# A change to a kernel

A Trainium2 kernel in raw Bass. Each change is traced through the code before it is run; then its result is given, and at the end why.

## The inputs

From the reference program:

~~~python
D_MODEL = 1024
BATCH = 1
SEQ = 256
DEPTH = 2
GRID_W = 64
CTX_LEN = 256
HEAD_DIM = 64
ROPE_THETA = 10000.0
Q_BLOCK = 128
MLA_HEADS = 8
MLA_Q_RANK = 256
MLA_KV_RANK = 128
MLA_NOPE = 64
MLA_ROPE = 32
MLA_V = 64
SWA_HEADS = 8
SWA_KV_HEADS = 2
SWA_GROUP = SWA_HEADS // SWA_KV_HEADS
WINDOW = 128
DIFF_HEADS = D_MODEL // (2 * HEAD_DIM)
D_FF = 2816
ALPHA = (2 * DEPTH) ** 0.25
BETA = (8 * DEPTH) ** -0.25
LN_EPS = 1e-5
RMS_EPS = 1e-6
NEG_INF = -1e30
N_EVEN = (DEPTH + 1) // 2
N_ODD = DEPTH // 2
EVEN_Q_SIZES = (MLA_Q_RANK, SWA_HEADS * HEAD_DIM)
EVEN_KV_SIZES = (MLA_KV_RANK, MLA_ROPE, SWA_KV_HEADS * HEAD_DIM, SWA_KV_HEADS * HEAD_DIM)
EVEN_Q_COLS = sum(EVEN_Q_SIZES)
EVEN_IN = EVEN_Q_COLS + sum(EVEN_KV_SIZES)
EVEN_OUT = MLA_HEADS * MLA_V + SWA_HEADS * HEAD_DIM
DIFF_QK_COLS = DIFF_HEADS * 2 * HEAD_DIM
ODD_IN = 3 * DIFF_QK_COLS
ODD_OUT = DIFF_HEADS * 2 * HEAD_DIM
DEPTH_2 = 1
D_MIX = 2 * D_MODEL
D_SSD = D_MIX // 2
D_SC = D_MIX - D_SSD
CHUNK = 128
def setup_inputs(seed=0):
    out = dict(first_inputs(seed))
    for name, value in second_inputs(seed + 1).items():
        if name != "x":
            out[name + "_2"] = value
    return out
def setup_inputs(seed=0):
    import zlib
    import numpy as np
    out = dict(_drawn_inputs(seed))
    spreads = {}
    factors = {'b_mod': 4.126,
     'ffn_conv_b': 6.977,
     'mla_q_norm': 8.0,
     'mla_w_qb': 3.184,
     'mla_kv_norm': 8.0,
     'swa_sink': 8.0,
     'diff_lam_q1': 3.116,
     'diff_lam_k2': 5.614,
     'diff_subln_g': 35.689,
     'sc_norm_2': 3.288,
     'norm_ffn_2': 2.896,
     'router_group_b_2': 33.216,
     'router_expert_b_2': 3.875,
     'norm_final_2': 22.785}
    for name, (base, spread) in spreads.items():
        noise = np.random.default_rng([zlib.crc32(name.encode()), seed]).standard_normal(out[name].shape)
        drawn = base * np.exp(spread * noise) if base else spread * noise
        out[name] = __import__('jax').numpy.asarray(drawn.astype(out[name].dtype))
    for name, factor in factors.items():
        out[name] = (out[name] * factor).astype(out[name].dtype)
    return out
~~~

## The kernel

This version passes the check below. Parts that the changes do not touch are left out, as marked.

~~~python
import math
from contextlib import ExitStack, nullcontext
import numpy as np
import concourse.bass as bass
from concourse import mybir
F32 = mybir.dt.float32
F32R = mybir.dt.float32r
ALU = mybir.AluOpType
ACT = mybir.ActivationFunctionType
AX = mybir.AxisListType
D = 1024
F = 2816
NF = F // 128
S = 256
NT = 272
# ... lines 16 to 21 left out
SLOTS = 3
SLOT = 2048
# ... lines 24 to 29 stand in the diff
TILES = (1, 0, 3, 2)
def vec_layout():
    at, n = {}, 0
# ... lines 33 to 41 left out
        at[name] = (n, cols)
# ... lines 43 to 45 left out
    at, n = {}, 0
# ... lines 47 to 52 left out
        at[name] = (n, cols)
# ... lines 54 to 74 left out
    at, n = const_layout()
# ... lines 76 to 118 left out
FIRST_TILES = ((0, 128, "kept.qa", 0), (128, 128, "kept.qa", 1), (256, 128, "kept.kv"), (320, 96, "kept.kr"),
               (416, 128, "kept.ks"), (544, 128, "kept.vs"))
FIRST = 672
def chunk_plan():
# ... lines 123 to 141 left out
    p += ffn_plan(1)
    p += [(("win", i), 2048) for i in range(24)]
# ... lines 144 to 152 stand in the diff
def ffn_plan(l):
    p = []
# ... lines 155 to 164 left out
def pack_k(w):
    k, m = w.shape
    return w.reshape(k // 128, 128, m).transpose(1, 0, 2).reshape(128, -1)
def host_chunk(x, key):
    kind = key[0]
# ... lines 170 to 202 left out
    if kind == "win":
        w = x["w_in_2"][0]
        bch = w[:, 3088:].reshape(D, 3, 8, 128).transpose(0, 2, 1, 3).reshape(D, 3072)
        i = key[1]
        return pack_k(w[:, 256 * i:256 * i + 256] if i < 12 else bch[:, 256 * (i - 12):256 * (i - 12) + 256])
    if kind == "wout":
        half, i = key[1:]
        return pack_k(x["w_out_2"][0][1024 * half:1024 * half + 1024, 256 * i:256 * i + 256])
    if kind in ("eg", "eu"):
# ... lines 212 to 218 stand in the diff
        for s in range(2):
            a[32 * j + s, 2 * j + s] = 1.0
# ... lines 221 to 230 left out
    at, n = vec_layout()
# ... lines 232 to 269 left out
    def up(self, name, *key):
        signal = name.split(".")[0]
        assert self.home.setdefault(signal, self.engine) == self.engine, name
        n = self.count[signal] = self.count.get(signal, 0) + 1
        assert self.value.setdefault((name,) + key, n) == n, (name, key)
        return (self.final[signal] if self.final else None), 1
    def at(self, name, *key):
        if not self.final:
            return None, 1
        return self.final[name.split(".")[0]], self.value[(name,) + key]
class Banks:
    def __init__(self):
        self.of = {}
        self.begin()
    def begin(self):
        self.order, self.freed = list(range(8)), {}
    def take(self, *key):
        self.of[key] = self.order.pop(0)
        return self.of[key], self.freed.get(self.of[key])
    def give(self, bank, *mark):
        self.order.append(bank)
        self.freed[bank] = mark
class Count:
    def step(self, *args, **kw):
        return self
    def If_ne(self, *args):
        return nullcontext()
# ... lines 297 to 300 left out
    dma_start = wait_ge = then_inc = reg_load = alloc_register = step
def build(nc, wts, xin, meta, vecs, conds, csts, out):
    vat, nv = vec_layout()
    cat, ncst = const_layout()
    plan = chunk_plan()
    index = {key: n for n, (key, _) in enumerate(plan)}
    with ExitStack() as ctx:
        sb = lambda name, shape: ctx.enter_context(nc.sbuf_tensor(name, shape, F32))
        sem = lambda name: ctx.enter_context(nc.semaphore(name))
        X = sb("X", [128, 8, 512])
        XF = X.rearrange("p a b -> p (a b)")
        base = nc.sbuf_base - 4 * 8 * 512
        mrow = sb("mrow", [128, 512])
        assert nc.sbuf_base == base + 4 * (8 * 512 + 512)
        late_x = nc.alloc_sbuf_tensor_at("late_x", [128, 4096 - 8 * NT + 512], F32, offset=base + 4 * 8 * NT)
        base = nc.sbuf_base
        ring = sb("ring", [128, SLOTS * SLOT])
        WH, WL = (ctx.enter_context(nc.sbuf_tensor(n, [128, SPLITS * SLOT], F32R)) for n in ("WH", "WL"))
        HH, HL = (ctx.enter_context(nc.sbuf_tensor(n, [128, 16 * NT], F32R)) for n in ("HH", "HL"))
        deep_size = (SLOTS + 2 * SPLITS) * SLOT + 32 * NT
        assert nc.sbuf_base == base + 4 * deep_size
        deep = nc.alloc_sbuf_tensor_at("deep", [128, deep_size], F32, offset=base)
# ... lines 323 to 328 stand in the diff
        vec = sb("vec", [128, nv])
        modv = [sb(f"modv{l}", [128, 48, 2]) for l in range(2)]
# ... lines 331 to 336 left out
        flag = ctx.enter_context(nc.sbuf_tensor("flag", [128, 1], mybir.dt.int32))
        sides = ctx.enter_context(nc.sbuf_tensor("sides", [128, 2 * NP], mybir.dt.int32))
        ps = ctx.enter_context(nc.psum_tensor("ps", [128, 8, 512], F32))
        s_w = [sem(f"s_w{i}") for i in range(SLOTS + 5)]
        s_v, s_c, s_m, s_cd, s_out, s_over = (
# ... lines 342 to 347 stand in the diff
        def V(name, i=0, n=1):
            return vec[:, vat[name][0] + i:vat[name][0] + i + n]
        def C(name, n=None):
            return cst[:, cat[name][0]:cat[name][0] + (n or cat[name][1])]
        def B(*key):
            return ps[:, banks.of[key], :]
# ... lines 354 to 384 left out
        turn, chunk_of_turn = [], []
# ... lines 386 to 400 left out
        def act_high(e, n, ahead=3):
# ... lines 402 to 409 left out
        def dve_low(e, n, ahead=2):
# ... lines 411 to 418 left out
        def weights(e, n):
# ... lines 420 to 424 left out
        def pe_warm(e, b, n, x):
            for _ in range(n):
                e.matmul(ps[:, b, :], x[:, 0:128], x[:, 0:512], start=True, stop=True)
# ... lines 428 to 431 left out
        def two_tiles(e, n, w, o, x, name, by_k, arrive=None):
            order = [(m, k) for k in range(8) for m in range(2)] if by_k else [(m, k) for m in range(2) for k in range(8)]
# ... lines 434 to 438 left out
                    t.then_inc(*(up("used", n) if m else up("tile", *name)))
# ... lines 440 to 448 left out
                        t.then_inc(*(up("used", cs[0]) if m else up("tile", *names[0])))
# ... lines 450 to 458 left out
                t.then_inc(*(up("used", cs[1]) if m else up("tile", *names[1])))
# ... lines 460 to 684 left out
        def pe_out_pair(e, key, src, arrive, n, tag):
            c = index[key + (0,)]
            bs = [bank(e, "out", key, m) for m in range(2)]
# ... lines 688 to 690 left out
        def pe_out(e, key, nk, src, arrive, n, mt_per, l, tag, mean=True, pair=False):
# ... lines 692 to 706 left out
                    t.then_inc(*(up("used", c) if m == mt_per - 1 else up("tile", *key, j)))
# ... lines 708 to 736 left out
        def act_out(e, key, mt_per, tag=None):
# ... lines 738 to 751 left out
                    e.wait_ge(*(at("used", c) if m == mt_per - 1 else at("tile", *key, j)))
# ... lines 753 to 773 left out
        def pe_ffn(e, F_):
            l, n = F_.l, F_.n
            H = parts(8, n)
            for half in range(2):
                if half == 0:
                    bs = [(bank(e, "gate", l, f), bank(e, "up", l, f)) for f in range(2)]
# ... lines 780 to 849 left out
                    e.tensor_tensor(F_.SG[:, z, :], F_.SG[:, z, :], B("up", l, f)[:, 0:n],
                                    ALU.mult).then_inc(*up("gated", l, f))
# ... lines 852 to 923 left out
        def pe_inputs(e):
# ... lines 925 to 927 left out
            bs = [bank(e, *name) for _, _, *name in FIRST_TILES]
# ... lines 929 to 975 left out
        def pe_tiles(e, c, tiles, ends=True, n=512):
# ... lines 977 to 982 left out
                t.then_inc(*(up("used", c) if ends and x == len(tiles) - 1 else up("tile", *name)))
# ... lines 984 to 1030 left out
            done = [at("used", index["abk", 3]) if name[0] == "kept.vs" else at("tile", *name) for _, _, *name in FIRST_TILES]
# ... lines 1032 to 1219 left out
        def pe_scores(e, j):
            kind, p, lat, qt = UNITS[j]
            bs = [bank(e, "scores", j, s) for s in range(2)]
# ... lines 1223 to 1391 left out
                    t.then_inc(*(up("used", n) if c else up("tile", "vd", i)))
# ... lines 1393 to 1414 left out
                    act_keep(e, Kd[:, h, :], 128, ("kept.kd", h), at("used", c) if m else at("tile", "kept.kd", h))
# ... lines 1416 to 1421 left out
                    e.wait_ge(*(at("used", n) if c else at("tile", "vd", i)))
# ... lines 1423 to 1429 left out
                    act_keep(e, Qd[:, h, :], 128, ("kept.qd", h), at("used", c) if m else at("tile", "kept.qd", h), 256)
# ... lines 1431 to 1700 left out
            t.then_inc(*(up("used", c) if m else up("tile", *name)))
        def win_done(f):
            c = index["win", f // 2]
            return at("used", c) if f % 2 else at("tile", "win", f)
        def pe_win(e):
            bank(e, "stat", "mix")
            bs = [[bank(e, "win", 2 * i + m) for m in range(2)] for i in range(2)]
# ... lines 1708 to 2009 left out
        def pe_head_out(e, h):
# ... lines 2011 to 2014 left out
            pair = (h - 1, h)
# ... lines 2016 to 2147 left out
                    t.then_inc(*(up("used", c) if m else up("tile", "wout", half, i)))
# ... lines 2149 to 2191 left out
        def act_wout(e):
            for half in (1, 0):
                for i in range(4):
                    act_high(e, index["wout", half, i])
                    if half:
                        if i == 0:
                            act_last_tiles(e)
                        for x in (2 * i, 2 * i + 1):
                            e.wait_ge(*at("ys_unit", x))
                            e.activation(YP[0][:, x, :], YS[:, x, :], ACT.Copy).then_inc(*up("ys_high", x))
# ... lines 2202 to 2205 left out
        def dve_wout(e):
            for half in (1, 0):
                for i in range(4):
# ... lines 2209 to 2212 left out
                    for m in range(2):
                        j = 2 * i + m
                        e.wait_ge(*(at("used", c) if m else at("tile", "wout", half, i)))
                        e.tensor_tensor(R[:, j, :], R[:, j, :], B("wout", half, j)[:, 0:NT],
                                        ALU.add).then_inc(*up("mixed", half, j))
# ... lines 2218 to 2226 left out
        UT = tuple(PARTS[:, a:a + 3072].rearrange("p (c f) -> p c f", c=3) for a in (0, 3072))
        SLOTP = PARTS[:, 6144:7680].rearrange("p (z c s) -> p z c s", z=2, c=3)
        PF = SLOTP.bitcast(F32)
# ... lines 2230 to 2237 stand in the diff
            a = tail[:, top[0]:top[0] + n]
            top[0] += n
# ... lines 2240 to 2245 left out
        UM, HT2 = late(8, NT), late(512)
# ... lines 2247 to 2250 left out
        masks, place, past = late(64), late(3, 16), late(3, 16)
        mask = masks[:, 0:48].rearrange("p (c x) -> p c x", c=3)
        slot_at, slot_b, pair_weight = late(3, 8), late(3, 8), late(3, 8)
        limit, more, CW = late(16), late(16), late(8)
        gm, ex, gs, w1, w2, group_ranked = (col[:, i, :] for i in range(6))
        SGE = deep[:, 13 * SLOT:13 * SLOT + 512]
        OTHER = deep[:, 12 * SLOT:13 * SLOT], late_x[:, 0:SLOT]
        UB8 = {"mix": UB, "ffn": UM}
        over_g = arena[:, 0:4 * NT].rearrange("p (a b) -> p a b", a=4)
# ... lines 2260 to 2262 left out
        def over(a, n=4):
# ... lines 2264 to 2271 left out
        def dve_route(e):
# ... lines 2273 to 2285 left out
            e.tensor_reduce(gm, gl, AX.X, ALU.max).then_inc(*up("route", "group", 0))
            e.tensor_reduce(m1, el, AX.X, ALU.max).then_inc(*up("route", "first", 0))
            e.wait_ge(*at("route", "group", 0))
            e.tensor_tensor(gh, gl, over(gm), ALU.is_equal).then_inc(*up("route", "group", 1))
            e.wait_ge(*at("route", "first", 0))
            e.tensor_tensor(h1, el, over_experts(m1), ALU.is_equal).then_inc(*up("route", "first", 1))
            e.wait_ge(*at("route", "group", 1))
            e.tensor_tensor(gh, gh, rank, ALU.mult).then_inc(*up("route", "group", 2))
            e.wait_ge(*at("route", "first", 1))
            e.tensor_tensor(h1, h1, ranks, ALU.mult).then_inc(*up("route", "first", 2))
            e.wait_ge(*at("route", "group", 2))
            e.tensor_reduce(group_ranked, gh, AX.X, ALU.max).then_inc(*up("route", "group", 3))
            e.wait_ge(*at("route", "first", 2))
            e.tensor_reduce(ranked, h1, AX.X, ALU.max).then_inc(*up("route", "first", 3))
            e.wait_ge(*at("route", "group", 3))
            e.tensor_tensor(gh, gh, over(group_ranked), ALU.is_equal).then_inc(*up("route", "group", 4))
            e.wait_ge(*at("route", "first", 3))
            e.tensor_tensor(h1, h1, over_experts(ranked), ALU.is_equal).then_inc(*up("route", "first", 4))
# ... lines 2304 to 2306 left out
            e.scalar_tensor_tensor(out=rest, in0=h1, scalar=-3e38, in1=el, op0=ALU.mult, op1=ALU.add).then_inc(*up("route", "rest"))
            e.wait_ge(*at("route", "rest"))
            e.tensor_reduce(m2, rest, AX.X, ALU.max).then_inc(*up("route", "second", 0))
            e.wait_ge(*at("route", "second", 0))
            e.tensor_tensor(h2, rest, over_experts(m2), ALU.is_equal).then_inc(*up("route", "second", 1))
            e.wait_ge(*at("route", "second", 1))
            e.tensor_tensor(h2, h2, ranks, ALU.mult).then_inc(*up("route", "second", 2))
            e.wait_ge(*at("route", "second", 2))
            e.tensor_reduce(ranked, h2, AX.X, ALU.max).then_inc(*up("route", "second", 3))
            e.wait_ge(*at("route", "second", 3))
            e.tensor_tensor(h2, h2, over_experts(ranked), ALU.is_equal).then_inc(*up("route", "second", 4))
            e.wait_ge(*at("route", "second", 4))
            e.tensor_tensor(rest, h1, h2, ALU.add).then_inc(*up("route", "both"))
            e.wait_ge(*at("route", "both"))
            dve_by_pair(e, mask, rest).then_inc(*up("route", "mask"))
        def dve_places(e):
            e.wait_ge(*at("route", "mask"))
            e.wait_ge(*at("gather.counts"))
# ... lines 2325 to 2327 left out
            e.tensor_scalar(more[:, 8:16], b[:, 48:56], 64.0, 32.0, ALU.is_gt, ALU.mult).then_inc(*up("route", "places"))
# ... lines 2329 to 2338 left out
            e.tensor_tensor(slot_b, slot_b, place[:, :, 8:16], ALU.add).then_inc(*up("route", "second_slot"))
            e.wait_ge(*at("route", "second_slot"))
            e.tensor_tensor(slot_at, slot_at, slot_b, ALU.add).then_inc(*up("route", "slot"))
            e.tensor_scalar(sides[:, 0:NP], b[:, 48:56], 32.0, float(SLOT), ALU.is_le, ALU.mult)
            e.tensor_scalar(sides[:, NP:2 * NP], b[:, 48:56], 64.0, float(SLOT), ALU.is_le, ALU.mult).then_inc(*up("route", "sides"))
            e.wait_ge(*at("route", "slot"))
        def dve_slots(e, q):
            if q >= 2:
                e.wait_ge(*at("gather.turn", 2 * q - 3))
# ... lines 2348 to 2354 stand in the diff
            e.wait_ge(*at("flag.limit"))
            e.tensor_tensor(more, b[:, 48:64], limit, ALU.subtract).then_inc(*up("flag.past"))
            e.wait_ge(*at("flag.past"))
            e.tensor_reduce(small[:, 0:1], more, AX.X, ALU.max).then_inc(*up("flag.most"))
            e.wait_ge(*at("flag.most"))
            e.tensor_scalar(flag[:, :], small[:, 0:1], 0.0, None, ALU.is_gt).then_inc(*up("flag"))
        def dve_weights(e):
            gl = lg[:, :, 0:4]
            e.tensor_tensor(ew, gl, over(gm), ALU.subtract).then_inc(*up("route", "group_gap"))
            e.tensor_tensor(m2, m2, m1, ALU.subtract).then_inc(*up("route", "gaps"))
            e.wait_ge(*at("route", "gaps"))
            e.tensor_tensor(m2, m2, gh, ALU.mult).then_inc(*up("route", "chosen_gap"))
            e.wait_ge(*at("route", "chosen_gap"))
            e.tensor_reduce(ex, m2, AX.X, ALU.add).then_inc(*up("route", "gap"))
            e.wait_ge(*at("route_exp.group"))
            e.tensor_reduce(gs, ew, AX.X, ALU.add).then_inc(*up("route", "group_sum"))
            e.wait_ge(*at("route", "group_sum"))
            e.wait_ge(*at("route_exp.gap"))
            e.scalar_tensor_tensor(out=w1, in0=ex, scalar=1.0, in1=gs, op0=ALU.add, op1=ALU.mult).then_inc(*up("route", "whole"))
# ... lines 2374 to 2376 left out
            e.tensor_tensor(w2, ex, w1, ALU.mult).then_inc(*up("route", "w2"))
# ... lines 2378 to 2380 left out
            e.tensor_tensor(flat[0], flat[0], over(w1, 16), ALU.mult).then_inc(*up("route", "scaled"))
            e.wait_ge(*at("route", "scaled"))
            e.tensor_tensor(rest, h1, h2, ALU.add).then_inc(*up("route", "weights"))
            e.wait_ge(*at("route", "weights"))
# ... lines 2385 to 2390 left out
        def pe_ut(e, c):
            o = TOFF[c]
            for a in range(2):
                b = bank(e, "gather.ut", c, a)
                for k in range(4):
                    t = e.transpose(ps[:, b, 128 * k:128 * k + 128], UM[:, 4 * a + k, o:o + 128], ident)
# ... lines 2397 to 2403 stand in the diff
                t = e.matmul(ps[:, b, 16 * c:64], C("ones"), masks[:, 0:64 - 16 * c], start=False, stop=c == 3)
            t.then_inc(*up("gather.counts"))
            banks.give(b, "flag.past")
        def pe_gather(e, q):
# ... lines 2408 to 2438 stand in the diff
            for p in (2 * q, 2 * q + 1):
                for c in range(3):
# ... lines 2441 to 2472 stand in the diff
            for c in range(3):
                for a in range(2):
                    e.wait_ge(*at("gather.ut", c, a))
                    e.activation(UT[0][:, c, 512 * a:512 * a + 512], B("gather.ut", c, a),
# ... lines 2477 to 2488 stand in the diff
                                ALU.subtract).then_inc(*up("ut_low", c, a))
# ... lines 2490 to 2527 stand in the diff
            return r
        def pe_pair_in(e, kind, p):
            b = bank(e, kind, p)
            for i in range(2):
                q = chunk_step(kind, p, i)
                e.wait_ge(*chunks_landed(q))
                e.wait_ge(*at("other", q))
# ... lines 2535 to 2541 stand in the diff
        def pe_pair_turn(e, p):
            b = bank(e, "expert_turn", p)
# ... lines 2544 to 2547 left out
            banks.give(b, "ht", p)
# ... lines 2549 to 2564 stand in the diff
                for n in range(2):
                    banks.give(bs[n], "y_low", p, n)
        def pe_scatter(e, p):
            for j in range(8):
                b = bank(e, "scatter", p, j)
# ... lines 2570 to 2585 stand in the diff
                if p > 1:
                    pe_scatter(e, p - 2)
                if p == 0:
# ... lines 2589 to 2608 stand in the diff
            pe_scatter(e, NP - 1)
        def act_silu(e, p):
            e.wait_ge(*at("used.pair", chunk_step("eg", p, 1)))
            if p:
                e.wait_ge(*at("expert_turn", p - 1))
            e.activation(SGE, B("eg", p), ACT.Silu).then_inc(*up("expert_silu", p))
        def act_y(e, p):
            if p:
                e.wait_ge(*at("scatter", p - 1, 7))
            for n in range(2):
                e.wait_ge(*(at("tile", "ey") if p == NP - 1 and n == 0 else at("used.pair", chunk_step("ed", p, 1))))
# ... lines 2620 to 2646 stand in the diff
        def dve_pair_turn(e, p):
            e.wait_ge(*at("expert_turn", p))
            if p:
                e.wait_ge(*at("used.pair", chunk_step("ed", p - 1, 1)))
            e.tensor_copy(HT2, B("expert_turn", p)).then_inc(*up("ht", p))
        def dve_up(e, p):
# ... lines 2653 to 2659 stand in the diff
            for n in range(2):
# ... lines 2661 to 2667 left out
        def dve_experts(e):
            for p in range(NP):
                if p:
                    dve_pair_turn(e, p - 1)
                if p > 1:
# ... lines 2673 to 2697 stand in the diff
            b, freed = over_banks.take(*key)
# ... lines 2699 to 2701 left out
        def routing_column(x):
            return x if x < NP else NP + partner(x)
        def pe_over(e):
            over_banks.order = [b for b in range(8) if b not in (banks.of["ey", NP - 1, 0], banks.of["ey", NP - 1, 1])]
            e.wait_ge(*at("added", NP - 2, 7))
            e.wait_ge(*at("over_added.comb"))
            for x in range(NE):
# ... lines 2709 to 2715 left out
                for y, kind in enumerate(("eg", "eu")):
                    e.wait_ge(s_over, 32 * (3 * x + y + 1))
                    for m in range(4):
                        b = over_bank(e, kind, x, m)
                        for k in range(8):
                            t = e.matmul(ps[:, b, 0:NT], deep[:, 512 * k + 128 * m:512 * k + 128 * m + 128], UM[:, k, :],
# ... lines 2722 to 2725 left out
                for j in range(8):
                    b = over_bank(e, "ed", x, j)
# ... lines 2728 to 2735 stand in the diff
        def act_over(e):
            e.wait_ge(*at("used.pair", chunk_step("ed", NP - 1, 1)))
            for x in range(NE):
                for m in range(4):
                    e.wait_ge(*at("over_out.in", "eg", x, m))
                    if x and m == 0:
                        e.wait_ge(*at("over_out", x - 1, 7))
                    e.activation(over_g[:, m, :], O("eg", x, m)[:, 0:NT], ACT.Silu).then_inc(*up("over_silu", x, m))
            e.wait_ge(*at("over_added", NE - 1, 7))
        def dve_over(e):
            e.wait_ge(*at("used.pair", chunk_step("ed", NP - 1, 1)))
# ... lines 2747 to 2755 left out
            for x in range(NE):
# ... lines 2757 to 2759 left out
                for m in range(4):
                    e.wait_ge(*at("over_silu", x, m))
                    e.tensor_tensor(over_g[:, m, :], over_g[:, m, :], over_c, ALU.mult).then_inc(*up("over_added.weighed", x, m))
                    e.wait_ge(*at("over_added.weighed", x, m))
                    e.wait_ge(*at("over_out.in", "eu", x, m))
                    e.tensor_tensor(over_g[:, m, :], over_g[:, m, :], O("eu", x, m)[:, 0:NT],
                                    ALU.mult).then_inc(*up("over_added.h", x, m))
                for j in range(8):
                    e.wait_ge(*at("over_out", x, j))
                    e.tensor_tensor(R[:, j, :], R[:, j, :], O("ed", x, j)[:, 0:NT], ALU.add).then_inc(*up("over_added", x, j))
            e.wait_ge(*at("over_added", NE - 1, 7))
        def sp_over(e):
            for x in range(NE):
                for y, kind in enumerate(("eg", "eu", "ed")):
                    if y:
                        e.wait_ge(*at("over_out.in", ("eg", "eu")[y - 1], x, 3))
                    elif x:
                        e.wait_ge(*at("over_out", x - 1, 7))
                    else:
                        e.wait_ge(*at("used.pair", chunk_step("ed", NP - 1, 1)))
                    for i in range(2):
                        m = index[kind, x, i]
                        src = wts[int(offs[m]):int(offs[m + 1])].rearrange("(p c) -> p c", p=128)
# ... lines 2783 to 2806 left out
        def scalar_program(e):
# ... lines 2808 to 2828 left out
            for j in range(8):
                e.wait_ge(*at("added", NP - 1, j))
# ... lines 2831 to 2856 left out
        offs = np.cumsum([0] + [128 * c for _, c in plan])
        whole_free = {("kvb", 0): ("key_tile", 3), ("qb", 0): ("query_tile", 3), ("qb", 1): ("query_tile", 7),
                      ("kvb", 1): ("key_tile", 7)}
        def slot_free(m):
            key = plan[m][0]
            if key[0] in ("mod", "modc"):
# ... lines 2863 to 2871 stand in the diff
                return at("used", [m for m in chunk_of_turn if turn[m] % SPLITS == (place - SLOTS) % SPLITS][-1])
            return at("used", index["wout", 0, 3])
        def sync_program(e):
            for n, (key, c) in enumerate(plan):
# ... lines 2876 to 2885 stand in the diff
                    e.wait_ge(*slot_free(before[-1]))
                e.dma_start(raw(n), src).then_inc(s_w[slot_of[n]], 16)
                if key[0] == "modc" and key[1] % 2 == 0:
                    i = key[1] // 2
                    e.dma_start(XF[:, 1024 * i:1024 * i + 1024], xin[:, 1024 * i:1024 * i + 1024]).then_inc(s_x[i], 16)
# ... lines 2891 to 2896 stand in the diff
                e.wait_ge(*at("normed", "fin", z - 1))
# ... lines 2898 to 2910 left out
        for engine, program in (("PE", tensor_program), ("ACT", scalar_program), ("DVE", vector_program),
                                ("SP", sync_program)):
            run(engine, program, Count())
        marks.final = {name: sem(name) for name in marks.home}
# ... lines 2915 to 2929 left out
            run("PE", tensor_program, e)
def kernel(**inputs):
# ... lines 2932 to 2948 left out
    args = [nc.dram_tensor(k, v.shape, F32, kind="ExternalInput").ap() for k, v in arrays.items()]
# ... lines 2950 to 2954 left out
~~~

## The check

Each version is built for the chip and then run in the instruction-level simulator with its race detector on. The run must end, and the outputs must be finite and agree with the reference within bounds. A version can fail by a data race, a semaphore race, a deadlock, NaN or inf, wrong values, a read of memory that it has not written, or a refusal by the build. The simulator fills memory that was never written with NaN and refuses most reads of bytes that still belong to an earlier tile.

## Change 1, to the kernel above

~~~diff
--- before.py
+++ after.py
@@ -24,6 +24,7 @@
 SPLITS = 3
 ARENA = 16800
 TAIL = 14912
+AHEAD = 8768
 HALF = NF // 2
 NP = NE // 2
 DOUBLES = 6
@@ -144,9 +145,11 @@
     p += [(("wout", half, i), 2048) for half in (1, 0) for i in range(4)]
     for e in range(NP + 1):
         if e < NP:
-            p += [((kind, x, i), 2048) for kind in ("eg", "eu") for i in range(2) for x in (e, partner(e))]
+            p += [(("eg", x, i), 2048) for i in range(2) for x in (e, partner(e))]
         if e:
             p += [(("ed", x, i), 2048) for i in range(2) for x in (e - 1, partner(e - 1))]
+        if e < NP:
+            p += [(("eu", x, i), 2048) for i in range(2) for x in (e, partner(e))]
     return p
 def partner(p):
     return 4 * (3 - p // 4) + p % 4
@@ -212,7 +215,8 @@
         w = x["expert_w_gate_2" if kind == "eg" else "expert_w_up_2"][0, key[1]]
         return pack_k(w[512 * key[2]:512 * key[2] + 512])
     if kind == "ed":
-        return pack_k(x["expert_w_down_2"][0, key[1]][256 * key[2]:256 * key[2] + 256])
+        w = x["expert_w_down_2"][0, key[1]][256 * key[2]:256 * key[2] + 256]
+        return w.reshape(2, 128, 2, 512).transpose(1, 2, 0, 3).reshape(128, -1)
 def mod_rows():
     a = np.zeros((128, 8), np.float32)
     for j in range(4):
@@ -323,6 +327,7 @@
         base = nc.sbuf_base
         arena = sb("arena", [128, ARENA])
         PARTS = nc.alloc_sbuf_tensor_at("parts", [128, 2 * HALF * 512], F32R, offset=base)
+        ahead = nc.alloc_sbuf_tensor_at("ahead", [128, 2 * SLOT], F32, offset=base + 4 * AHEAD)
         assert nc.sbuf_base == base + 4 * ARENA
         cst = sb("cst", [128, ncst])
         tail = nc.alloc_sbuf_tensor_at("tail", [128, ARENA - TAIL + cat["ident"][0]], F32, offset=base + 4 * TAIL)
@@ -342,6 +347,7 @@
             sem(n) for n in ("s_v", "s_c", "s_m", "s_cd", "s_out", "s_over"))
         s_x = [sem(f"s_x{i}") for i in range(4)]
         s_e = [sem(f"s_e{i}") for i in range(DOUBLES)]
+        s_first, s_last = sem("s_first"), [sem(f"s_last{i}") for i in range(2)]
         VEC, CST, META, COND = (s_v, 16), (s_c, 16), (s_m, 16), (s_cd, 16)
         marks, banks, over_banks, chosen = Marks(), Banks(), Banks(), {}
         up, at = marks.up, marks.at
@@ -2230,8 +2236,9 @@
         PT = PARTS[:, 7680:7680 + 4 * NT].rearrange("p (g t) -> p g t", g=4)
         Y = PARTS[:, 8768:9792], PARTS[:, 9792:10816]
         FILL = HL[:, 16 * NT - 512:16 * NT]
+        LAST = ("ed", NP - 1, 1)
         XG = arena[:, 10816:14912].rearrange("p (z k s) -> p z k s", z=2, k=8)
-        RSTD = arena[:, 10816:10816 + NT]
+        RSTD = arena[:, 12864:12864 + NT]
         top[0] = 0
         def late(*shape):
             n = int(np.prod(shape))
@@ -2348,7 +2355,7 @@
             e.tensor_tensor(SLOTP[:, q % 2, :, :].rearrange("p c (g s) -> p c g s", g=2),
                             C("slot").unsqueeze(1).unsqueeze(1).to_broadcast([128, 3, 2, 128]),
                             slot_at[:, :, 2 * q:2 * q + 2].unsqueeze(3).to_broadcast([128, 3, 2, 128]),
-                            ALU.is_equal).then_inc(*up("slots", q))
+                            ALU.is_equal).then_inc(*up("route.slots", q))
         def dve_limits(e):
             b = B("gather.counts")
             e.tensor_scalar(limit[:, 8:16], limit[:, 0:8], -1.0, 128.0, ALU.mult, ALU.add).then_inc(*up("flag.limit"))
@@ -2397,7 +2404,7 @@
                 t.then_inc(*up("gather.ut", c, a))
         def pe_counts(e):
             b = bank(e, "gather.counts")
-            pe_warm(e, b, 3, FILL)
+            pe_warm(e, b, 9, FILL)
             e.wait_ge(*at("route", "mask"))
             e.matmul(ps[:, b, 0:64], C("tri"), masks, start=True, stop=False)
             for c in range(1, 4):
@@ -2408,31 +2415,41 @@
             bs = [bank(e, "gather", q, j) for j in range(2)]
             if q == 0:
                 pe_warm(e, bs[0], 9, FILL)
-            e.wait_ge(*at("slots", q))
-            for j in range(4):
+            e.wait_ge(*at("route.slots", q))
+            if q == 0:
+                for k, p in ((0, 0), (2, 0), (0, 1), (1, 0), (1, 1), (2, 1), (3, 0), (3, 1)):
+                    for c in (1, 2, 0):
+                        e.wait_ge(*at("ut_low" if p else "ut_high", c, 0))
+                        t = pe_gather_block(e, q, bs[k // 2], k, p, c)
+                    if p and k % 2:
+                        t.then_inc(*up("gather", q, k // 2))
+                for b, j in zip(bs, range(2)):
+                    banks.give(b, *gathered_by(q, j))
+            for j in range(2 if q == 0 else 0, 4):
                 b = bs[j] if j < 2 else bank(e, "gather", q, j)
                 for k in (2 * j, 2 * j + 1):
-                    o = ps[:, b, 256 * (k % 2):256 * (k % 2) + 256]
-                    for i, (p, c) in enumerate(((0, 0), (0, 1), (0, 2), (1, 1), (1, 2), (1, 0))):
-                        if q == k == 0:
-                            if i == 4:
-                                pe_warm(e, bs[1], 6, FILL)
-                            e.wait_ge(*at("ut_low" if p else "ut_high", c, 1))
-                        t = e.matmul(o, UT[p][:, c, 128 * k:128 * k + 128], SLOTP[:, q % 2, c, :], start=i == 0, stop=i == 5)
+                    for p in range(2):
+                        for c in (1, 2, 0):
+                            if q == 0:
+                                e.wait_ge(*at("ut_low" if p else "ut_high", c, 1))
+                            t = pe_gather_block(e, q, b, k, p, c)
                 t.then_inc(*up("gather", q, j))
                 banks.give(b, *gathered_by(q, j))
+        def pe_gather_block(e, q, b, k, p, c):
+            return e.matmul(ps[:, b, 256 * (k % 2):256 * (k % 2) + 256], UT[p][:, c, 128 * k:128 * k + 128],
+                            SLOTP[:, q % 2, c, :], start=(p, c) == (0, 1), stop=(p, c) == (1, 0))
         def gathered_by(q, j):
-            return "xg_dve" if j % 2 else "xg_act", q, j
+            return "gathered_dve.xg" if j % 2 else "gathered_act.xg", q, j
         def xg_copy(q, j):
-            return XG[:, q % 2, 2 * j:2 * j + 2, :], B("gather", q, j).rearrange("p (k s) -> p k s", k=2)
+            return XG[:, 1 - q % 2, 2 * j:2 * j + 2, :], B("gather", q, j).rearrange("p (k s) -> p k s", k=2)
         def act_xg(e, q):
             for j in (0, 2):
                 e.wait_ge(*at("gather", q, j))
-                e.activation(*xg_copy(q, j), ACT.Copy).then_inc(*up("xg_act", q, j))
+                e.activation(*xg_copy(q, j), ACT.Copy).then_inc(*up("gathered_act.xg", q, j))
         def dve_xg(e, q):
             for j in (1, 3):
                 e.wait_ge(*at("gather", q, j))
-                e.tensor_copy(*xg_copy(q, j)).then_inc(*up("xg_dve", q, j))
+                e.tensor_copy(*xg_copy(q, j)).then_inc(*up("gathered_dve.xg", q, j))
         def pe_slot_weights(e, q):
             b = bank(e, "gather.weights", q)
             e.wait_ge(*at("route.pair_weight"))
@@ -2441,32 +2458,31 @@
                     t = e.matmul(ps[:, b, p % 2:p % 2 + 1], PF[:, q % 2, c, 128 * (p % 2):128 * (p % 2) + 128],
                                  pair_weight[:, c, p:p + 1], start=c == 0, stop=c == 2)
             t.then_inc(*up("gather.weights", q))
-            banks.give(b, "slot_weights", q)
+            banks.give(b, "gathered_dve.weights", q)
         def pe_turn_slots(e, p):
             b = bank(e, "gather.turn", p)
             for c in range(3):
                 o = TOFF[c]
                 t = e.transpose(ps[:, b, o:o + 128], PF[:, p // 2 % 2, c, 128 * (p % 2):128 * (p % 2) + 128], ident)
             t.then_inc(*up("gather.turn", p))
-            banks.give(b, "pt", p)
+            banks.give(b, "gathered_act.pt", p)
         def dve_slot_weights(e, q):
             e.wait_ge(*at("gather.weights", q))
-            e.tensor_copy(CW[:, 2 * q:2 * q + 2], B("gather.weights", q)[:, 0:2]).then_inc(*up("slot_weights", q))
+            e.tensor_copy(CW[:, 2 * q:2 * q + 2], B("gather.weights", q)[:, 0:2]).then_inc(*up("gathered_dve.weights", q))
         def act_pt(e, p):
             e.wait_ge(*at("gather.turn", p))
             if p >= 4:
                 e.wait_ge(*at("scatter", p - 4, 7))
-            e.activation(PT[:, p % 4, :], B("gather.turn", p)[:, 0:NT], ACT.Copy).then_inc(*up("pt", p))
+            e.activation(PT[:, p % 4, :], B("gather.turn", p)[:, 0:NT], ACT.Copy).then_inc(*up("gathered_act.pt", p))
         def pe_routing(e):
             pe_by_token(e, "ffn", "rw", 20, "ffn", banks.of["tokens", "ffn"])
             pe_ut(e, 0)
             pe_token_turn(e, "ffn", 20, RSTD)
             pe_ut(e, 1)
             pe_ut(e, 2)
+            for c, a in LOW_ORDER:
+                banks.give(banks.of["gather.ut", c, a], "ut_low", c, a)
             pe_counts(e)
-            for c in (1, 2, 0):
-                for a in range(2):
-                    banks.give(banks.of["gather.ut", c, a], "ut_low", c, a)
             pe_gather(e, 0)
         def act_routing(e):
             e.activation(small[:, 126:127], EPS6, ACT.Exp)
@@ -2477,12 +2493,13 @@
                                  ACT.Copy).then_inc(*up("ut_high", c, a))
             chosen["act"] = e.alloc_register("side_act")
             act_other(e, "eg", 0, 0)
+            act_xg(e, 0)
             act_other(e, "eg", 0, 1)
-            act_xg(e, 0)
             act_route(e, "group", "group_gap", ew)
             act_route(e, "gap", "gap", ex)
-        def dve_ut_low(e, c):
-            for a in range(2):
+        LOW_ORDER = ((1, 0), (1, 1), (2, 0), (0, 0), (2, 1), (0, 1))
+        def dve_ut_low(e, blocks):
+            for c, a in blocks:
                 h = slice(512 * a, 512 * a + 512)
                 e.wait_ge(*at("ut_high", c, a))
                 e.tensor_tensor(UT[1][:, c, h], B("gather.ut", c, a), UT[0][:, c, h].bitcast(F32),
@@ -2490,38 +2507,48 @@
         def dve_routing(e):
             dve_token_row(e, "ffn", 20, RSTD)
             dve_route(e)
-            dve_ut_low(e, 1)
+            dve_ut_low(e, LOW_ORDER[:2])
             dve_places(e)
             dve_slots(e, 0)
-            dve_ut_low(e, 2)
-            dve_ut_low(e, 0)
+            dve_ut_low(e, LOW_ORDER[2:])
+            dve_xg(e, 0)
             dve_limits(e)
-            dve_xg(e, 0)
             dve_weights(e)
             dve_slots(e, 1)
         def chunk_step(kind, p, i):
             return (index[kind, p, i] - first_expert) // 2
+        def chunk_place(q):
+            return (deep, 2 * SLOT * ((q - 1) % DOUBLES)) if q else (ahead, 0)
         def chunks_landed(q):
-            return s_e[q % DOUBLES], 32 * (q // DOUBLES + 1)
+            return (s_e[(q - 1) % DOUBLES], 32 * ((q - 1) // DOUBLES + 1)) if q else (s_first, 32)
         def act_other(e, kind, p, i):
             q = chunk_step(kind, p, i)
             if (kind, i) == ("eg", 0):
                 e.wait_ge(*at("route", "sides"))
                 e.load(chosen["act"], sides[0:1, NP + p:NP + p + 1])
                 chosen["act", p] = e.snap(chosen["act"], min_val=0, max_val=SLOT)
+            v = chosen["act", p]
+            m, a = chunk_place(q)
+            if (kind, p, i) == LAST:
+                e.wait_ge(*at("used.pair", q - 2))
+                for n in range(2):
+                    e.wait_ge(s_last[n], 32)
+                    e.activation(OTHER[q % 2][:, 1024 * n:1024 * n + 1024], m[:, bass.ds(v + a + 1024 * n, 1024)],
+                                 ACT.Copy).then_inc(*up("other", q, n))
+                return
             e.wait_ge(*chunks_landed(q))
             if q >= 2:
                 e.wait_ge(*at("used.pair", q - 2))
-            v = chosen["act", p]
-            e.activation(OTHER[q % 2], deep[:, bass.ds(v + 2 * SLOT * (q % DOUBLES), SLOT)], ACT.Copy).then_inc(*up("other", q))
+            e.activation(OTHER[q % 2], m[:, bass.ds(v + a, SLOT)], ACT.Copy).then_inc(*up("other", q))
         def pe_side(e, p):
             e.wait_ge(*at("route", "sides"))
             e.load(chosen["pe"], sides[0:1, p:p + 1])
             chosen["pe", p] = e.snap(chosen["pe"], min_val=0, max_val=SLOT)
         def pe_four(e, o, x, p, q, s, start, stop):
-            a = 2 * SLOT * (q % DOUBLES) + s
-            tiles = ((1, deep[:, a:a + 512]), (2, deep[:, a + SLOT:a + SLOT + 512]), (3, OTHER[q % 2][:, s:s + 512]),
-                     (0, deep[:, bass.ds(chosen["pe", p] + a, 512)]))
+            m, a = chunk_place(q)
+            a += s
+            tiles = ((1, m[:, a:a + 512]), (2, m[:, a + SLOT:a + SLOT + 512]), (3, OTHER[q % 2][:, s:s + 512]),
+                     (0, m[:, bass.ds(chosen["pe", p] + a, 512)]))
             for t, w in tiles:
                 c = slice(32 * t, 32 * t + 32)
                 r = e.matmul(o[c, :], x[:, c], w, start=start, stop=stop)
@@ -2535,7 +2562,7 @@
                 for k in range(4 * i, 4 * i + 4):
                     if kind == "eg" and p % 2 == 0 and k % 2 == 0:
                         e.wait_ge(*at(*gathered_by(p // 2, k // 2)))
-                    x = XG[:, p // 2 % 2, k, 128 * (p % 2):128 * (p % 2) + 128]
+                    x = XG[:, 1 - p // 2 % 2, k, 128 * (p % 2):128 * (p % 2) + 128]
                     t = pe_four(e, ps[:, b, :], x, p, q, 512 * (k - 4 * i), k == 0, k == 7)
                 t.then_inc(*up("used.pair", q))
             banks.give(b, "expert_silu" if kind == "eg" else "expert_h", p)
@@ -2549,16 +2576,19 @@
         def pe_pair_out(e, p, i):
             bs = [banks.of["ey", p, n] if i else bank(e, "ey", p, n) for n in range(2)]
             q = chunk_step("ed", p, i)
-            e.wait_ge(*chunks_landed(q))
-            e.wait_ge(*at("other", q))
+            last = ("ed", p, i) == LAST
+            if not last:
+                e.wait_ge(*chunks_landed(q))
+                e.wait_ge(*at("other", q))
             if i == 0:
                 e.wait_ge(*at("ht", p))
-            by_half = p == NP - 1 and i
-            order = [(k, n) for n in range(2) for k in (2 * i, 2 * i + 1)] if by_half else \
-                    [(k, n) for k in (2 * i, 2 * i + 1) for n in range(2)]
-            for k, n in order:
-                t = pe_four(e, ps[:, bs[n], :], HT2[:, 128 * k:128 * k + 128], p, q, 1024 * (k - 2 * i) + 512 * n, k == 0, k == 3)
-                if by_half and (k, n) == (3, 0):
+            for n in range(2):
+                if last:
+                    e.wait_ge(s_last[n], 32)
+                    e.wait_ge(*at("other", q, n))
+                for k in (2 * i, 2 * i + 1):
+                    t = pe_four(e, ps[:, bs[n], :], HT2[:, 128 * k:128 * k + 128], p, q, 1024 * n + 512 * (k - 2 * i), k == 0, k == 3)
+                if last and n == 0:
                     t.then_inc(*up("tile", "ey"))
             t.then_inc(*up("used.pair", q))
             if i:
@@ -2570,16 +2600,15 @@
                 if j % 4 == 0:
                     e.wait_ge(*at("y_low", p, j // 4))
                 if j == 0:
-                    e.wait_ge(*at("pt", p))
+                    e.wait_ge(*at("gathered_act.pt", p))
                 for h in range(2):
                     t = e.matmul(ps[:, b, 0:NT], Y[h][:, 128 * j:128 * j + 128], PT[:, p % 4, :], start=h == 0, stop=h == 1)
                 t.then_inc(*up("scatter", p, j))
                 banks.give(b, "added", p, j)
         def pe_experts(e):
             chosen["pe"] = e.alloc_register("side_pe")
+            pe_side(e, 0)
             for p in range(NP):
-                if p == 0:
-                    pe_side(e, p)
                 pe_pair_in(e, "eg", p)
                 if p:
                     pe_pair_turn(e, p - 1)
@@ -2589,20 +2618,21 @@
                     pe_slot_weights(e, 0)
                     pe_turn_slots(e, 0)
                     pe_turn_slots(e, 1)
-                if p % 2 == 0 and p + 2 < NP:
-                    pe_gather(e, p // 2 + 1)
-                    pe_slot_weights(e, p // 2 + 1)
+                if p % 2 and p + 1 < NP:
+                    pe_gather(e, (p + 1) // 2)
+                    pe_slot_weights(e, (p + 1) // 2)
                 if p + 2 < NP:
                     pe_turn_slots(e, p + 2)
-                pe_pair_in(e, "eu", p)
                 if p:
                     pe_pair_out(e, p - 1, 0)
                     pe_pair_out(e, p - 1, 1)
+                pe_pair_in(e, "eu", p)
                 if p + 1 < NP:
                     pe_side(e, p + 1)
             pe_pair_turn(e, NP - 1)
+            flag_load(e, "pe")
+            pe_scatter(e, NP - 2)
             pe_pair_out(e, NP - 1, 0)
-            pe_scatter(e, NP - 2)
             pe_pair_out(e, NP - 1, 1)
             with over_capacity(e, "pe"):
                 pe_over(e)
@@ -2620,27 +2650,29 @@
                 e.activation(Y[0][:, 512 * n:512 * n + 512], B("ey", p, n), ACT.Copy).then_inc(*up("y_high", p, n))
         def act_experts(e):
             for p in range(NP):
-                act_other(e, "eu", p, 0)
+                if p:
+                    act_other(e, "ed", p - 1, 0)
+                else:
+                    act_other(e, "eu", 0, 0)
                 act_silu(e, p)
-                act_other(e, "eu", p, 1)
                 if p == 0:
                     act_pt(e, 0)
                     act_pt(e, 1)
-                if p % 2 == 0 and p + 2 < NP:
-                    act_xg(e, p // 2 + 1)
+                if p % 2 and p + 1 < NP:
+                    act_xg(e, (p + 1) // 2)
                 if p + 2 < NP:
                     act_pt(e, p + 2)
                 if p:
-                    act_other(e, "ed", p - 1, 0)
                     act_other(e, "ed", p - 1, 1)
+                    act_other(e, "eu", p, 0)
+                    act_y(e, p - 1)
+                act_other(e, "eu", p, 1)
                 if p + 1 < NP:
                     act_other(e, "eg", p + 1, 0)
                     act_other(e, "eg", p + 1, 1)
-                else:
-                    act_other(e, "ed", p, 0)
-                    act_other(e, "ed", p, 1)
-                if p:
-                    act_y(e, p - 1)
+            flag_load(e, "act")
+            act_other(e, "ed", NP - 1, 0)
+            act_other(e, "ed", NP - 1, 1)
             with over_capacity(e, "act"):
                 act_over(e)
             act_y(e, NP - 1)
@@ -2653,7 +2685,7 @@
             e.wait_ge(*at("expert_silu", p))
             e.wait_ge(*at("used.pair", chunk_step("eu", p, 1)))
             if p % 2 == 0:
-                e.wait_ge(*at("slot_weights", p // 2))
+                e.wait_ge(*at("gathered_dve.weights", p // 2))
             e.scalar_tensor_tensor(out=SGE, in0=SGE, scalar=CW[:, p:p + 1], in1=B("eu", p), op0=ALU.mult,
                                    op1=ALU.mult).then_inc(*up("expert_h", p))
         def dve_y(e, p):
@@ -2673,25 +2705,28 @@
                     dve_scatter(e, p - 2)
                 if p == 0:
                     dve_slot_weights(e, 0)
-                if p % 2 == 0 and p + 2 < NP:
-                    dve_xg(e, p // 2 + 1)
-                    dve_slot_weights(e, p // 2 + 1)
-                    if p + 4 < NP:
-                        dve_slots(e, p // 2 + 2)
-                dve_up(e, p)
+                if p % 2 and p + 1 < NP:
+                    q = (p + 1) // 2
+                    dve_xg(e, q)
+                    dve_slot_weights(e, q)
+                    if 2 * q + 2 < NP:
+                        dve_slots(e, q + 1)
                 if p:
                     dve_y(e, p - 1)
+                dve_up(e, p)
+            flag_load(e, "dve")
             dve_pair_turn(e, NP - 1)
             dve_scatter(e, NP - 2)
             with over_capacity(e, "dve"):
                 dve_over(e)
             dve_y(e, NP - 1)
             dve_scatter(e, NP - 1)
+        def flag_load(e, name):
+            chosen["over", name] = e.alloc_register("over_" + name)
+            e.wait_ge(*at("flag"))
+            e.reg_load(chosen["over", name], flag[0:1, 0:1])
         def over_capacity(e, name):
-            r = e.alloc_register("over_" + name)
-            e.wait_ge(*at("flag"))
-            e.reg_load(r, flag[0:1, 0:1])
-            return e.If_ne(r, 0)
+            return e.If_ne(chosen["over", name], 0)
         def O(*key):
             return ps[:, over_banks.of[key], :]
         def over_bank(e, *key):
@@ -2728,8 +2763,8 @@
                     for k in range(4):
                         if j == 0:
                             e.wait_ge(*at("over_added.h", x, k))
-                        t = e.matmul(ps[:, b, 0:NT], deep[:, 1024 * k + 128 * j:1024 * k + 128 * j + 128], over_g[:, k, :],
-                                     start=k == 0, stop=k == 3)
+                        a = 1024 * (2 * (k // 2) + j // 4) + 512 * (k % 2) + 128 * (j % 4)
+                        t = e.matmul(ps[:, b, 0:NT], deep[:, a:a + 128], over_g[:, k, :], start=k == 0, stop=k == 3)
                     t.then_inc(*up("over_out", x, j))
                     over_banks.give(b, "over_added", x, j)
             e.wait_ge(*at("over_added", NE - 1, 7))
@@ -2863,9 +2898,11 @@
                 return at("used", m)
             return at(*whole_free[key]) if whole[m] else at("low", m)
         def double_free(q, side):
-            place = 2 * (q % DOUBLES) + side
-            if q >= DOUBLES:
+            if q == 0:
+                return at("used", index["wout", 1, 0])
+            if q > DOUBLES:
                 return at("used.pair", q - DOUBLES)
+            place = 2 * (q - 1) + side
             if place < SLOTS:
                 return slot_free([m for m in range(first_expert) if slot_of[m] == place][-1])
             if place < SLOTS + 2 * SPLITS:
@@ -2876,10 +2913,18 @@
                 src = wts[int(offs[n]):int(offs[n + 1])].rearrange("(p c) -> p c", p=128)
                 if n >= first_expert:
                     q, side = divmod(n - first_expert, 2)
-                    if q < DOUBLES or side == 0:
+                    if q <= DOUBLES or side == 0:
                         e.wait_ge(*double_free(q, side))
-                    a = 2 * SLOT * (q % DOUBLES) + SLOT * side
-                    e.dma_start(deep[:, a:a + SLOT], src).then_inc(s_e[q % DOUBLES], 16)
+                    place, a = chunk_place(q)
+                    a += SLOT * side
+                    if key == LAST:
+                        pair = [wts[int(offs[m]):int(offs[m + 1])].rearrange("(p c) -> p c", p=128) for m in (n, n + 1)]
+                        for h in range(2):
+                            for z in range(2):
+                                o = a + SLOT * z + 1024 * h
+                                e.dma_start(place[:, o:o + 1024], pair[z][:, 1024 * h:1024 * h + 1024]).then_inc(s_last[h], 16)
+                    elif n < len(plan) - 1:
+                        e.dma_start(place[:, a:a + SLOT], src).then_inc(s_e[(q - 1) % DOUBLES] if q else s_first, 16)
                     continue
                 before = [m for m in range(n) if slot_of[m] == slot_of[n]]
                 if before:
@@ -2891,6 +2936,7 @@
                 if key == ("modc", 7):
                     e.dma_start(vec[:, :], vecs).then_inc(s_v, 16)
                     e.dma_start(cst[:, :], csts).then_inc(s_c, 16)
+            flag_load(e, "sp")
             with over_capacity(e, "sp"):
                 sp_over(e)
             for a, z in ((0, 4), (4, 7), (7, 8)):
~~~

### Trace

1. The diff in order:
- `AHEAD = 8768` is added; the plan becomes eg, then ed of the previous pair, then eu.
- The `ed` weights are repacked by column half.
- `ahead` aliases arena words 8768 to 12864; `s_first` and two `s_last` are new.
- `RSTD` moves to 12864; `slots` becomes `route.slots`.
- `pe_counts` warms 9 times; `pe_gather` gets a new order for q = 0.
- XG uses half `1 - q % 2`; the marks become `gathered_act.*` and `gathered_dve.*`.
- The ut banks are given before `pe_counts`; `LOW_ORDER` is new.
- `chunk_place` shifts the deep slots by one; the `LAST` chunk lands in halves.
- In the expert loops `pe_gather` for pairs 2, 4, 6 moves from even p to odd p; ed comes before eu.
- `flag_load` is split from `over_capacity`; `pe_over` re-indexes ed; `sync_program` follows.

2. Plan order against consumption. For p = 0: eg steps 0, 1; eu steps 2, 3. For p = 1: eg 4, 5; ed of pair 0 6, 7; eu 8, 9. PE consumes eg p, ed p-1, eu p, which matches. ACT copies ed(p-1,0), ed(p-1,1), eu(p,0), eu(p,1), eg(p+1), so `OTHER[q % 2]` keeps step order. The last two steps are ed 7. This closes.

3. Deep slots. Step 1 goes to place 0, step 6 to place 5, step 7 to place 0 after `used.pair` 1 (`q - DOUBLES`). `chunks_landed(7)` is `s_e[0] >= 64`: step 1 added 32 and step 7 adds 32. Step 0 uses `s_first >= 32`. LAST is step 47, with NP = 8 (`partner` shows pairs 0 to 7): place (46 % 6) = 4, `s_last[h]` receives 2 * 16 = 32 for each half, and the second plan entry is skipped by `n < len(plan) - 1`. The wait before it is `used.pair` 41, whose place was 40 % 6 = 4. This closes.

4. The ed packing. The host layout is (128, n, k, 512), so offset 1024 n + 512 k. PE reads `1024 * n + 512 * (k - 2 * i)`. `pe_over` uses 1024 * (2 * (k // 2) + j // 4) + 512 * (k % 2) + 128 * (j % 4), where half k // 2 starts at 2048. They agree.

5. Does `ahead` collide with XG or Y? XG half 0 is 10816 to 12864 and half 1 is 12864 to 14912. q = 0 now writes half 1, outside `ahead`. q = 1 writes half 0 at p = 1, after waiting on `gather` 1, which PE issues after the step 0 matmuls; the Trainium skill states that matmuls complete in program order. Y[0] from 8768 is written at p = 1, after `used.pair` of ed 0. Those orders hold. Who uses 8768 to 12864 when `("used", wout 1,0)` is reached is in left-out lines, so this stays open.

6. XG reuse. q = 2 writes half 1 at p = 3, with readers p = 0, 1 already past; q = 3 writes half 0 at p = 5, with readers p = 2, 3 past. The reads use `1 - p // 2 % 2`, which agrees. Closed.

7. The waits that moved with `pe_gather`. Its line `e.wait_ge(*at("route.slots", q))` was PE's wait for the DVE write of `SLOTP[:, q % 2]`. Before, p = 0 ran `pe_gather(e, 1)` and then `pe_turn_slots(e, 2)`. Now p = 0 fails `if p % 2 and p + 1 < NP`, yet `if p + 2 < NP: pe_turn_slots(e, p + 2)` still issues turn 2. That transpose reads `PF[:, p // 2 % 2, c, ...]` with p = 2, which is half 1, a bitcast of SLOTP half 1. `pe_turn_slots` has no wait except the one inside `bank`. Does anything else order it after `dve_slots(e, 1)`?

8. DVE order in `dve_routing`: xg 0, `dve_limits`, `dve_weights`, then `dve_slots(e, 1)`. PE waits in `pe_experts` before turn 2, bank waits apart: `route.sides`, `chunks_landed` of steps 0 and 1, `gathered_*.xg` of q = 0, `other` 0 and 1, and `route.pair_weight` in `pe_slot_weights(e, 0)`. The routing weights are formed in `dve_weights`, before slots 1. Sharing the signal `route` does not help, because the awaited value is the earlier count. ACT's marks on this path, xg 0 and other 0 and 1, do not wait for slots 1 either.

9. The bank wait of turn 2. Assume all eight banks cycle, with A and B ahead of the six ut banks. After the gives the queue is A, B, u10, u11, u20, u00, u21, u01. Counts takes A and returns it (`flag.past`). Gather 0 takes B and u10 and returns them, then u11, then u20. eg 0 takes u00, weights 0 takes u21, turn 0 u01, turn 1 A, turn 2 B. B's mark is `gathered_act.xg, 0, 0`, and A's is `flag.past`; both precede slots 1. The only p = 0 mark after slots 1 on DVE is `gathered_dve.weights` 0, whose bank went back only two takes earlier and is far down the queue. So nothing orders the pair.

10. Timing. The DVE write of slots 1 covers 3 * 256 = 768 elements per partition and starts about when `pair_weight` is signalled. PE then has six one-column matmuls and six transposes before turn 2, which is short. The read can fall before or during the write, giving a wrong or unwritten PT for pair 2.

11. Later trips. p = 2 issues turn 4 on half 0, needing slots 2. `pe_scatter(e, 0)` just before it waits for `y_low` 0, and `dve_y(e, 0)` at p = 1 follows `dve_slots(e, 2)`. p = 4 closes in the same way with `y_low` 2. Only p = 0 is exposed. The reverse direction, `dve_slots(2)` overwriting half 0, waits for `gather.turn` 1, after which no reader of q = 0 remains.

12. Remaining places. `flag_load` sits after `flag` is raised in `dve_limits`; PE, ACT, DVE and SP each load before their `If_ne`. ACT's wait for `used.pair` 45 before LAST is reached, because PE issues eu 7 earlier. No cycle is visible.

13. Weighing. The unordered SLOTP half 1 access between the DVE `is_equal` write and the PE transpose of turn 2 exists on every schedule and is met in the first expert trip. The early landing in `ahead` is open but unproved. The forecast is a data race reported on that access.

Verdict before the run: it fails with a data race (chance of passing: 10 in 100).

### Result

The version failed with a data race.

~~~text
RaceCondition: Single-core race (core 0)
READ(parts_51) without proper synchronization with prior op WRITE(parts_51) which is DVE instruction #1344, but this READ is only synchronized with DVE instructions through #1343.
Prior Instruction I-6270 : DVE TensorTensor out=[dt.float32r@parts_51_set+6912:[[11264, 128], [1, 768]]] in=[dt.float32@cst_set+2566:[[2790, 128], [0, 3], [0, 2], [1, 128]], dt.float32@tail_53_set+3180:[[3424, 128], [8, 3], [1, 2], [0, 128]]] op=AluOpType.is_equal  update:S[route]++1
Current Instruction I-16541 :  PE Matmult wait:S[gathered_act]>=1 out=[dt.float32@ps_set+1024:[[4096, 128], [1, 128]]] in=[dt.float32@cst_set+1536:[[2790, 128], [1, 128]], dt.float32@parts_51_set+6912:[[11264, 128], [1, 128]]] start_tensor_calc=True stop_tensor_calc=True is_transpose=True tile_size=(128, 128) tile_position=(0, 0) 
~~~

## Trying a fix

Steps 7 to 9 found it: offset 6912 is 6144 + 768, half 1 of `SLOTP`, written by `dve_slots(e, 1)`; the transpose of turn 2 waits only for `gathered_act` >= 1. `pe_turn_slots` must itself wait for `route.slots`, keeping the moved `pe_gather`.

~~~diff
--- before.py
+++ after.py
@@ -2462,4 +2462,5 @@
         def pe_turn_slots(e, p):
             b = bank(e, "gather.turn", p)
+            e.wait_ge(*at("route.slots", p // 2))
             for c in range(3):
                 o = TOFF[c]
~~~

The wait orders turn 2 after the write of half 1, and covers turns 4 and 6 directly. No cycle appears: `dve_slots(e, 1)` needs no later PE work, and slots 2 and 3 wait only for turns 1 and 3 and earlier gathers. No count or space changes. The remaining risk is a fault this one hid, later in the reordered expert loops or in the halves of `LAST`; the printed waits there close. Chance of passing: 84 in 100.

The patched version passed the check.

The run reported no race and no deadlock; the patched version was not run on a chip. It cures the fault and keeps the change. PE work behind turn 2 now waits for that DVE write too; the wait is redundant at the other turns. The forecast's "wait only for turns 1 and 3 and earlier gathers" is false: `dve_up(e, 0)` also precedes slots 2 on DVE.

## Why change 1 failed

The rule comes from the message: a read is ordered only if the DVE instructions that PE has awaited, directly or through another engine, include the write. Before the change, p = 0 ran `pe_gather(e, 1)` first, and its `e.wait_ge(*at("slots", q))` held back the transposes behind it on PE.

A chip would be exposed too. The Trainium skill's architecture page says engines run in parallel and synchronize only through semaphores, so PE may read what half 1 held before the write, or half-written one-hot values.

The trace in hindsight. The forecast was right, by the real cause. Steps 7 and 8 decided it. Step 9 assumed its free-bank order, as steps 8 and 10 assumed the place of `pair_weight`, whose lines are left out; the message bears out the bank mark that step 9 derived.

Step 9 is false in "the only p = 0 mark after slots 1 on DVE is `gathered_dve.weights` 0": `dve_up(e, 0)` also raises `expert_h` 0 there. PE gives a bank that mark only after turn 2, so the finding stands.

Step 5's doubt about early use of `ahead` concerns code that stays in the patched version, where the simulator reported nothing.

To carry over. When a block containing a semaphore wait moves later, list the instructions on the same engine that stood behind it and relied on that wait for a read or a write. For each trip in which one of them now runs before the block, find another wait that orders it.
